# A change to a kernel

A Trainium2 kernel in Tile for eight cores. Each change is traced through the code before it is run; then its result is given, and at the end why.

## The inputs

From the reference program:

~~~python
D_MODEL = 1024
BATCH = 1
SEQ = 1024
DEPTH = 1
SB_HEAD_DIM = 64
SB_WIDTH = D_MODEL // 4
SB_HEADS = SB_WIDTH // SB_HEAD_DIM
SB_BLOCK = 128
DN_HEAD_DIM = 128
DN_WIDTH = D_MODEL // 2
DN_HEADS = DN_WIDTH // DN_HEAD_DIM
DN_CONV = 4
DN_CHUNK = 64
HG_VAL_DIM = 64
HG_KEY_DIM = 64
HG_WIDTH = D_MODEL // 4
HG_HEADS = HG_WIDTH // HG_VAL_DIM
HG_KEY_WIDTH = HG_HEADS * HG_KEY_DIM
HG_CHUNK = 16
D_MIX = SB_WIDTH + DN_WIDTH + HG_WIDTH
SPLIT_SIZES = (SB_WIDTH, SB_WIDTH, SB_WIDTH,
               3 * DN_WIDTH, DN_WIDTH, DN_HEADS, DN_HEADS,
               HG_KEY_WIDTH, HG_KEY_WIDTH, HG_WIDTH, HG_WIDTH)
D_IN_PROJ = sum(SPLIT_SIZES)
D_FF = -(-8 * D_MODEL // (3 * 256)) * 256
EPS = 1e-6
kernel_name = "hybrid_sb_gdn_hgrn2_trunk"
_drawn_inputs = setup_float32
def setup_float32(seed: int = 0) -> dict:
    key = jax.random.key(0)
    ks = jax.random.split(key, 20)
    f32 = jnp.float32
    def gain(k, shape):
        return 1.0 + 0.02 * jax.random.normal(k, shape, f32)
    dt = jnp.exp(jax.random.uniform(ks[6], (DEPTH, DN_HEADS), f32, math.log(1e-3), math.log(1e-1)))
    return {
        "x": jax.random.normal(ks[0], (BATCH, SEQ, D_MODEL), f32),
        "norm1": gain(ks[1], (DEPTH, D_MODEL)),
        "w_in": jax.random.normal(ks[2], (DEPTH, D_MODEL, D_IN_PROJ), f32) * D_MODEL ** -0.5,
        "sb_gain": gain(ks[3], (DEPTH, SB_HEAD_DIM)),
        "dn_conv": jax.random.normal(ks[4], (DEPTH, DN_CONV, 3 * DN_WIDTH), f32) * DN_CONV ** -0.5,
        "dn_a_log": jnp.log(jax.random.uniform(ks[5], (DEPTH, DN_HEADS), f32, 1.0, 16.0)),
        "dn_dt_bias": dt + jnp.log(-jnp.expm1(-dt)),
        "dn_gain": gain(ks[7], (DEPTH, DN_HEAD_DIM)),
        "hg_lb_logits": 0.1 * jax.random.normal(ks[8], (DEPTH, HG_KEY_WIDTH), f32),
        "hg_gain": gain(ks[9], (DEPTH, HG_VAL_DIM)),
        "w_out": jax.random.normal(ks[10], (DEPTH, D_MIX, D_MODEL), f32) * D_MIX ** -0.5,
        "norm2": gain(ks[11], (DEPTH, D_MODEL)),
        "w_gate": jax.random.normal(ks[12], (DEPTH, D_MODEL, D_FF), f32) * D_MODEL ** -0.5,
        "w_up": jax.random.normal(ks[13], (DEPTH, D_MODEL, D_FF), f32) * D_MODEL ** -0.5,
        "w_down": jax.random.normal(ks[14], (DEPTH, D_FF, D_MODEL), f32) * D_FF ** -0.5,
        "final_norm": gain(ks[15], (D_MODEL,)),
    }
def setup_float32(seed=0):
    import zlib
    import numpy as np
    out = dict(_drawn_inputs(seed))
    spreads = {}
    factors = {'norm1': 3.024,
     'sb_gain': 5.097,
     'dn_gain': 7.365,
     'hg_gain': 8.0,
     'norm2': 4.456,
     'final_norm': 2.861}
    for name, (base, spread) in spreads.items():
        noise = np.random.default_rng([zlib.crc32(name.encode()), seed]).standard_normal(out[name].shape)
        drawn = base * np.exp(spread * noise) if base else spread * noise
        out[name] = __import__('jax').numpy.asarray(drawn.astype(out[name].dtype))
    for name, factor in factors.items():
        out[name] = (out[name] * factor).astype(out[name].dtype)
    return out
def setup_inputs():
    return {k: jnp.asarray(v).astype(jnp.bfloat16) for k, v in setup_float32(0).items()}
~~~

## The kernel

This version passes the check below. Parts that the changes do not touch are left out, as marked.

~~~python
import numpy as np
import ml_dtypes
import concourse.bass as bass
from concourse import mybir
from concourse.kernels.custom_comms.mesh import (
    tile_mesh_allgather_device,
    tile_mesh_alltoall_device,
)
F32 = mybir.dt.float32
BF = mybir.dt.bfloat16
AF = mybir.ActivationFunctionType
OP = mybir.AluOpType
AX = mybir.AxisListType
EPS = 1e-6
LE = "natural_log_exp_and_others"
# ... lines 16 to 22 left out
def _tables():
    i = np.arange(128)
    t = {}
    t["ident"] = np.eye(128)
    t["tri"] = (i[:, None] <= i[None, :]).astype(np.float64)
    t["negm"] = np.where(i[None, :] >= i[:, None], 0.0, -1e30)
    lm = []
    for s in LEVELS:
        m = np.zeros((128, 128))
        blk = i // (2 * s)
        sec = (i // s) % 2
# ... lines 34 to 40 stand in the diff
    for s in LOW:
        if s == 0:
            hm.append((ps[:, None] == a[None, :]).astype(np.float64))
        else:
            hm.append(((ps[:, None] // (2 * s) == a[None, :] // (2 * s)) & ((ps[:, None] // s) % 2 == 0)
                       & ((a[None, :] // s) % 2 == 1)).astype(np.float64))
    t["hmask"] = np.concatenate(hm, 1)
    t["bmask"] = (i[:, None] // 32 == i[None, :] // 32).astype(np.float64)
    return t
def kernel(tc, ins, outs):
    nc = tc.nc
    V, S, G, T, SP = nc.vector, nc.scalar, nc.gpsimd, nc.tensor, nc.sync
    act = S.activation
# ... lines 54 to 58 left out
    st = ExitStack()
    with st:
        pers = st.enter_context(tc.sbuf_pool(name="pers", bufs=1))
        psum = st.enter_context(tc.psum_pool(name="psum", bufs=1))
        def P(shape, dt, name, pool=pers):
            return pool.tile(shape, dt, name=name)
        def pp(dt=F32):
            return psum.tile([128, 512 if dt == F32 else 1024], dt, name="pp", tag="pp", bufs=4)
        def pq(dt=F32):
            return psum.tile([128, 1024 if dt == F32 else 2048], dt, name="pq", tag="pq", bufs=2)
        ident = P([128, 128], BF, "ident")
# ... lines 70 to 73 left out
        d_id = nc.inline_tensor(tabs["ident"].astype(ml_dtypes.bfloat16), name="c_id")
# ... lines 75 to 78 left out
        sbm = cst_b[:, 448:576]
        hmask = cst_b[:, 576:768]
        bmask = cst_b[:, 768:896]
        eps = P([128, 1], F32, "eps")
        V.memset(eps[:], EPS)
        one1 = P([128, 1], BF, "one1")
        V.memset(one1[:], 1.0)
        S.preload_act_table_set(LE)
# ... lines 87 to 91 left out
        send = P([128, 8, 128], BF, "send")
        recv = P([128, 8, 128], BF, "recv")
        gmul = P([128, 8, 128], BF, "gmul")
        n12c = P([128, 16], F32, "n12c")
        n1c, n2c = n12c[:, 0:8], n12c[:, 8:16]
        gains = P([128, 256], BF, "gains")
# ... lines 98 to 104 stand in the diff
        wz = P([128, 8, 768], BF, "wz", phAB)
        hTo = P([128, 8, 128], BF, "hTo", phAB)
        x_all = P([128, 8, 1024], BF, "x_all", phAB)
# ... lines 108 to 115 stand in the diff
        def ldw(j):
            off = SP.snap(A[j] + 64 * r4 + sel * (B[j] - A[j]) + 64 * selr)
            SP.dma_start(out=w6[:, :, 64 * j:64 * (j + 1)], in_=win_v[:, :, bass.ds(off, 64)])
        S.dma_start(out=ident[:], in_=d_id[:, :])
        S.dma_start(out=n12[0:8, :], in_=ins["norm1"][0, :].rearrange("(k p) -> k p", p=128))
        S.dma_start(out=n12[8:16, :], in_=ins["norm2"][0, :].rearrange("(k p) -> k p", p=128))
# ... lines 122 to 137 left out
        SP.dma_start(out=scal[:, 0:1], in_=ins["dn_a_log"][0:1, bass.ds(r4, 1)].broadcast_to([128, 1]))
        SP.dma_start(out=scal[:, 1:2], in_=ins["dn_dt_bias"][0:1, bass.ds(r4, 1)].broadcast_to([128, 1]))
# ... lines 140 to 151 left out
        for c in range(3):
            cs = slice(512 * c, 512 * c + 512)
# ... lines 154 to 160 left out
        tile_mesh_alltoall_device(tc, recv[:], send[:], replica_groups=GROUP)
        with tc.manual_schedule(engines=ENG):
            _post(nc, tc, dict(locals()))
def norm_scale(E, ss, rstd, n_el):
    act = E["act"]
    act(rstd, ss, AF.Ln, bias=E["eps"][:], scale=1.0 / n_el)
    act(rstd, rstd, AF.Exp, scale=-0.5)
def _phase_a(nc, tc, E, dn, hook):
    V, S, G, T = nc.vector, nc.scalar, nc.gpsimd, nc.tensor
    act, pp, ident = E["act"], E["pp"], E["ident"]
    x_all, hT, w6, wab, n12c, n1c = E["x_all"], E["hT"], E["w6"], E["wab"], E["n12c"], E["n1c"]
    pool = E["apool"]
    pt = pp(BF)
    T.transpose(pt[:, 0:16], E["n12"][:, :], ident[0:16, 0:16])
    V.tensor_copy(n12c[:], pt[:, 0:16])
# ... lines 176 to 200 stand in the diff
        if 1 <= n < 9:
            norm_scale(E, ss[n - 1][:], ss[n - 1][:], 1024)
            trans(n - 1)
        if n >= 2:
            evac(n - 2)
        if n == 1:
            for j in range(6):
                fold(j)
                if dn and j == 1:
# ... lines 210 to 217 stand in the diff
    G.tensor_tensor(E["hTo"][:], E["hT"][:, :, bass.ds(gpid * 128, 128)],
# ... lines 219 to 234 stand in the diff
    def fin():
# ... lines 236 to 251 stand in the diff
    recv, gmul, w_out_t, x_own, n2c = E["recv"], E["gmul"], E["w_out_t"], E["x_own"], E["n2c"]
    wg_t, wu_t, P = E["wg_t"], E["wu_t"], E["P"]
    phC = E["st"].enter_context(tc.sbuf_pool(name="phC", bufs=1))
    wg2 = P([128, 8, 1280], BF, "wg2", phC)
# ... lines 256 to 259 left out
    for c in range(0, 1280, 512):
        cs, gs = slice(c, min(1280, c + 512)), slice(1536 + c, min(2816, 2048 + c))
# ... lines 262 to 267 left out
    SP.dma_start(out=fin_g[:], in_=ins["final_norm"].rearrange("(a c) -> a c", a=1).broadcast_to([128, 1024]))
    mix = P([128, 8, 128], BF, "mix", phC)
    mixT = P([128, 8, 128], BF, "mixT", phC)
    ptt = pp(BF)
    for h in range(2):
        ks = slice(4 * h, 4 * h + 4)
        V.tensor_tensor(mix[:, ks, :], recv[:, ks, :], gmul[:, ks, :], OP.mult)
# ... lines 275 to 283 left out
        ps = pp()
# ... lines 285 to 311 left out
    for c in range(6):
# ... lines 313 to 322 left out
        sg = phC.tile([128, 512], F32, name="sg", tag="sg", bufs=2)
# ... lines 324 to 334 left out
    for hf in range(2):
        cs = slice(512 * hf, 512 * hf + 512)
        for j in range(22):
            T.matmul(dps[:, cs], ffT[:, j, :], wd_t[:, j, cs], start=j == 0, stop=j == 21)
        V.tensor_tensor(x2[:, cs], dps[:, cs], x1[:, cs], OP.add)
        act(junk2[:, cs], x2[:, cs], AF.Square, accum_out=ss3[:, hf:hf + 1])
    V.tensor_tensor(ss3[:, 2:3], ss3[:, 0:1], ss3[:, 1:2], OP.add)
    norm_scale(E, ss3[:, 2:3], ss3[:, 3:4], 1024)
    fin = P([128, 1024], BF, "fin", phC)
    V.scalar_tensor_tensor(fin[:], x2[:], ss3[:, 3:4], fin_g[:], OP.mult, OP.mult)
    every = w_out_t
    tile_mesh_allgather_device(tc, every[:], fin[:], "R p c -> S p R c", replica_groups=GROUP)
    ov = E["out"][0].rearrange("(r p) c -> p r c", p=128)
    for r in range(8):
        (SP if r % 2 == 0 else S).dma_start(out=ov[:, r, :], in_=every[:, r, :])
def _sb_hg(nc, tc, E):
    V, S, G, T = nc.vector, nc.scalar, nc.gpsimd, nc.tensor
    act = S.activation
    pp, pq = E["pp"], E["pq"]
    hT, w6, ident, identf = E["hT"], E["w6"], E["ident"], E["identf"]
    sbm, hmask, bmask, eps = E["sbm"], E["hmask"], E["bmask"], E["eps"]
    send = E["send"]
    with tc.sbuf_pool(name="shp", bufs=1) as pool, tc.manual_schedule(engines=ENG):
        def P(shape, dt, name):
# ... lines 359 to 430 stand in the diff
            qv = qq[:].rearrange("p (b h s) -> p b h s", h=2, s=s)
            kv = kk_[:].rearrange("p (b h s) -> p b h s", h=2, s=s)
# ... lines 433 to 438 stand in the diff
                V.tensor_tensor(dv[:, :, 1, :], bv[:, :, 1, :], mid, OP.subtract)
# ... lines 440 to 460 stand in the diff
        V.tensor_copy(St[0][:], kvp[0:64, 0:64])
        G.tensor_copy(Sbf[0:64, 1, :], St[0][:])
        for c in range(1, 4):
# ... lines 464 to 471 stand in the diff
        for c in range(3):
# ... lines 473 to 489 stand in the diff
                for j in range(3):
                    s = LOW[3 * g3 + j]
                    for c in range(4):
                        for a in range(4):
                            ts = slice(128 * c + 32 * a, 128 * c + 32 * a + 32)
                            if s == 0:
                                l_, r_ = kk_[r, ts], qq[r, ts]
                            else:
                                l_ = r_ = lv[s, "flat"][r, ts]
                            T.matmul(lo[32 * a:32 * a + 32, 128 * j + 32 * c:128 * j + 32 * c + 32], l_, r_,
                                     start=True, stop=True)
                V.tensor_tensor(prod[:, 3 * g3:3 * g3 + 3, :].rearrange("p l (c t) -> p l c t", c=4),
# ... lines 502 to 507 stand in the diff
            V.tensor_tensor(ST[:, 4 * hh:4 * hh + 4, :].rearrange("p c (a t) -> p c a t", a=4),
                            red[:, 0:128].rearrange("p (c t) -> p c t", c=4).unsqueeze(2).broadcast_to([128, 4, 4, 32]),
                            bmask.rearrange("p (a t) -> p a t", a=4).unsqueeze(1).broadcast_to([128, 4, 4, 32]), OP.mult)
            act(ST[0:64, 4 * hh:4 * hh + 4, 64:128], hi[0:64, 0:256].rearrange("p (c t) -> p c t", c=4), AF.Copy)
# ... lines 512 to 586 stand in the diff
    pp, pq = E["pp"], E["pq"]
    hT, w6, wab, cvr, scal = E["hT"], E["w6"], E["wab"], E["cvr"], E["scal"]
    ident, tri, negm, lmask, eps, one1 = (E[k] for k in ("ident", "tri", "negm", "lmask", "eps", "one1"))
    send = E["send"]
    with tc.sbuf_pool(name="dnp", bufs=1) as pool, tc.manual_schedule(engines=ENG):
        def P(shape, dt, name, tag=None):
            return pool.tile(shape, dt, name=name, tag=tag or name)
        E["apool"] = pool
# ... lines 595 to 601 stand in the diff
                T.matmul(ps[:], w6[:, k, 128 * slot[j]:128 * slot[j] + 128], hT[:, k, 512 * half:512 * half + 512],
                         start=k == 0, stop=k == 7)
                if k % step == step - 1 and k < 7:
                    yield
            dst = pre[j][:, 3 + 512 * half:3 + 512 * half + 512]
            if eng is V:
                V.tensor_copy(dst, ps[:])
            else:
                act(dst, ps[:], AF.Copy)
        pk0 = proj(1, 0, S, 2)
        _phase_a(nc, tc, E, True, lambda n: next(pk0, None))
        run = lambda gen: [None for _ in gen]
        pt = pp(BF)
        T.transpose(pt[:, 0:12], cvr[:, :], ident[0:12, 0:12])
        cw = P([128, 12], F32, "cw")
        V.tensor_copy(cw[:], pt[:, 0:12])
        dg = P([128, 12, 128], BF, "dg")
        abp = pp()
# ... lines 620 to 626 stand in the diff
        sc32 = P([128, 2], F32, "sc32")
        V.tensor_copy(sc32[:], scal[:])
        xa = P([128, 8], F32, "xa")
        V.tensor_scalar(xa[:], abv[:, 0, :], sc32[:, 1:2], None, OP.add)
        ea = P([128, 8], F32, "ea")
        V.scalar_tensor_tensor(ea[:], xa[:], -1.0, xa[:], OP.mult, OP.min)
        act(ea[:], ea[:], AF.Exp)
        act(ea[:], ea[:], AF.Ln, bias=1.0)
        act(sc32[:, 0:1], sc32[:, 0:1], AF.Exp)
        beta = P([128, 8], F32, "beta")
        act(beta[:], abv[:, 1, :], AF.Exp, scale=-1.0)
        V.tensor_scalar(sc32[:, 0:1], sc32[:, 0:1], -1.0, None, OP.mult)
        V.scalar_tensor_tensor(ea[:], xa[:], 0.0, ea[:], OP.max, OP.add)
# ... lines 640 to 642 left out
        G.tensor_copy(grow[:], gg[:].unsqueeze(2).broadcast_to([128, 8, 128]))
        for j in (2, 0):
            for t in range(4):
                c = 4 * j + t
                G.tensor_tensor(dg[:, c, :], ident[:], cw[:, c:c + 1].broadcast_to([128, 128]), OP.mult)
        V.tensor_scalar(beta[:], beta[:], 1.0, None, OP.add)
# ... lines 649 to 651 left out
        idb = ident[:].unsqueeze(1).broadcast_to([128, 8, 128])
# ... lines 653 to 655 left out
        G.memset(mh[:], -0.5)
        Qz = [P([128, 8, 128], BF, "Qz%d" % i) for i in range(4)]
        for i in range(4):
            G.memset(Qz[i][:], 0.0)
        sil = P([128, 2, 1024], BF, "sil")
        sst = P([128, 16], F32, "sst")
        def conv(j, half, step=4):
            ps = pp()
            for t in range(4):
                T.matmul(ps[:], dg[:, 4 * j + t, :], pre[j][:, 512 * half + t:512 * half + t + 512], start=t == 0, stop=t == 3)
                if t % step == step - 1 and t < 3:
                    yield
            cs = slice(512 * half, 512 * half + 512)
            if j == 0:
                act(sil[:, j, cs], ps[:], AF.Silu)
            else:
                sgk = pool.tile([128, 512], F32, name="sgk", tag="sgk", bufs=2)
                act(sgk[:], ps[:], AF.Exp, scale=-1.0)
                act(sgk[:], sgk[:], AF.Ln, bias=1.0)
# ... lines 675 to 681 stand in the diff
                V.tensor_tensor(sq[:, cs], sil[:, j, cs], sil[:, j, cs], OP.mult)
                for c in range(4):
                    n = 4 * half + c
# ... lines 685 to 698 stand in the diff
                V.scalar_tensor_tensor(Em[:, n, :], rowb[:, 128 * n:128 * n + 128], gc[:, n:n + 1], negm,
                                       OP.subtract, OP.min)
            act(Em[:, 4 * h:4 * h + 4, :], Em[:, 4 * h:4 * h + 4, :], AF.Exp)
        erow = P([128, 1024], BF, "erow")
        act(erow[:], rowb[:], AF.Exp)
        sumsq(1)
# ... lines 705 to 710 left out
        G.tensor_tensor(rk[:], ssk, mh[:], OP.pow)
# ... lines 712 to 714 left out
        V.tensor_tensor(kds[:], glast[:], gc[:], OP.subtract)
        cd = P([128, 8], F32, "cd")
        act(cd[:], glast[:], AF.Exp)
        egc = P([128, 8], F32, "egc")
        act(egc[:], gc[:], AF.Exp)
        act(kds[:], kds[:], AF.Exp)
        S.preload_act_table_set("silu_and_others")
        XP, YP = pq(), pq()
        for g in range(2):
            T.matmul(XP[:, 512 * g:512 * g + 512], ident[:], X[:, 4 * g:4 * g + 4, :], start=True, stop=False,
                     skip_group_check=True)
        N = P([128, 8, 128], BF, "N")
        for g in range(2):
            ps = pp()
            for c in range(4):
                n = 4 * g + c
                kc = sil[:, 1, 128 * n:128 * n + 128]
                T.matmul(ps[:, 128 * c:128 * c + 128], kc, kc, start=True, stop=True)
            for c in range(4):
# ... lines 734 to 741 stand in the diff
        V.tensor_scalar(egc[:], egc[:], -1.0, None, OP.mult)
        irk = P([128, 8], F32, "irk")
        V.tensor_tensor(irk[:], ssk, rk[:], OP.mult)
# ... lines 745 to 747 left out
        def level(li, g):
            s = LEVELS[li]
            Q = Qz[li % 4]
            v1 = lambda t, n, h: t[:, n, :].rearrange("p (b h s) -> p b h s", h=2, s=s)[:, :, h, :]
            v4 = lambda t, h: t[:, 4 * g:4 * g + 4, :].rearrange("p n (b h s) -> p (n b) h s", h=2, s=s)[:, :, h, :]
            pv = lambda t, n, h: t[:, 128 * n:128 * n + 128].rearrange("p (b h s) -> p b h s", h=2, s=s)[:, :, h, :]
            pv4 = lambda t, h: t[:, 512 * g:512 * g + 512].rearrange("p (b h s) -> p b h s", h=2, s=s)[:, :, h, :]
            q1 = pp()
            for c in range(4):
                n = 4 * g + c
                T.matmul(q1[:, 64 * c:64 * c + 64].rearrange("p (b s) -> p b s", s=s), N[:, n, :], v1(X, n, 0),
                         start=True, stop=True)
            msk = lmask[:, 64 * li:64 * li + 64]
            if s == 64:
                V.tensor_tensor(v4(Q, 0), q1[:, 0:256].rearrange("p (n s) -> p n s", n=4),
                                msk.unsqueeze(1).broadcast_to([128, 4, 64]), OP.mult)
            else:
                V.tensor_tensor(Q[:, 4 * g:4 * g + 4, :].rearrange("p n (b h s) -> p n b h s", h=2, s=s)[:, :, :, 0, :],
                                q1[:, 0:256].rearrange("p (n b s) -> p n b s", n=4, s=s),
                                msk.rearrange("p (b s) -> p b s", s=s).unsqueeze(1).broadcast_to([128, 4, 64 // s, s]),
                                OP.mult)
            yield
            if li < 6:
                for n in range(4 * g, 4 * g + 4):
                    T.matmul(pv(XP, n, 0), Y[:, n, :], v1(Q, n, 0), start=False, stop=False, skip_group_check=True)
                act(v4(X, 0), pv4(XP, 0), AF.Copy)
            for n in range(4 * g, 4 * g + 4):
                T.matmul(pv(YP, n, 1), Q[:, n, :], v1(Y, n, 1), start=False, stop=False, skip_group_check=True)
            if g == 1:
                act(v4(Y, 1), pv4(YP, 1), AF.Copy)
            else:
                V.tensor_copy(v4(Y, 1), pv4(YP, 1))
# ... lines 780 to 812 left out
        qdec = P([128, 8, 128], BF, "qdec", "dg")
        def fills():
# ... lines 815 to 818 left out
            G.tensor_tensor(VK[:, :, 0:128], Vt[:], b8(irk[:]), OP.mult)
            for half in range(2):
                yield from proj(0, half, S, 4)
                yield
            for half in range(2):
                yield from conv(0, half, 2)
                yield
            sumsq(0)
            yield
            G.tensor_tensor(qdec[:], sil[:, 0, :].rearrange("p (n c) -> p n c", n=8),
# ... lines 829 to 833 left out
        fl = fills()
        for li in range(7):
            lg = [level(li, g) for g in range(2)]
            next(lg[0])
# ... lines 838 to 849 stand in the diff
        UW = P([128, 8, 256], BF, "UW", "g4")
        PT = P([128, 8, 128], BF, "PT", "pre0")
        RT = P([128, 8, 128], BF, "RT", "pre1")
        def uw(n):
            ps = pp()
            T.matmul(ps[:, 0:256], Y[:, n, :], VK[:, n, :], start=True, stop=True)
            act(UW[:, n, :], ps[:, 0:256], AF.Copy, scale=brk[:, n:n + 1])
        def prt(n):
            ps = pp()
            T.matmul(ps[:, 0:256], UW[:, n, 128:256], KA[:, n, :], start=True, stop=True)
            V.tensor_copy(PT[:, n, :], ps[:, 0:128])
            V.tensor_tensor(RT[:, n, :], ps[:, 128:256], qdec[:, n, :], OP.add)
# ... lines 862 to 866 left out
        S.preload_act_table_set(LE)
        Sf = [P([128, 128], F32, "Sf%d" % i) for i in range(2)]
        Sb = P([128, 8, 128], BF, "Sb", "pre2")
        OPS = pq()
        sso = P([128, 8], F32, "sso")
# ... lines 872 to 874 left out
        for n in range(8):
            oc = slice(128 * n, 128 * n + 128)
            if n < 7:
                ps = pp()
                T.matmul(ps[:, 0:128], KA[:, n, 0:128], UW[:, n, 0:128], start=True, stop=n == 0)
                if n > 0:
                    T.matmul(ps[:, 0:128], PT[:, n, :], Sb[:, n, :], start=False, stop=True)
                    V.scalar_tensor_tensor(Sb[:, n + 1, :], Sf[(n + 1) % 2][:], cd[:, n:n + 1], ps[:, 0:128], OP.mult, OP.add)
                    V.scalar_tensor_tensor(Sf[n % 2][:], Sf[(n + 1) % 2][:], cd[:, n:n + 1], ps[:, 0:128], OP.mult, OP.add)
                else:
                    V.tensor_copy(Sb[:, 1, :], ps[:, 0:128])
                    V.tensor_copy(Sf[0][:], ps[:, 0:128])
            T.matmul(OPS[:, oc], KA[:, n, 128:256], UW[:, n, 0:128], start=True, stop=n == 0)
            if n > 0:
# ... lines 889 to 901 stand in the diff
~~~

## The check

Each version is built for the chip and then run in the instruction-level simulator with its race detector on. The run must end, and the outputs must be finite and agree with the reference within bounds. A version can fail by a data race, a semaphore race, a deadlock, NaN or inf, wrong values, a read of memory that it has not written, or a refusal by the build. The simulator fills memory that was never written with NaN and refuses most reads of bytes that still belong to an earlier tile. Tile gives a tile its slot at its first write; tiles of one tag take their slots in the order in which the code first writes them, while other ready work may be reordered; a deadlock over slots is found when the kernel is built.

## Change 1, to the kernel above

~~~diff
--- before.py
+++ after.py
@@ -34,7 +34,7 @@
         m[(blk[:, None] == blk[None, :]) & (sec[:, None] == 1) & (sec[None, :] == 0)] = -1.0
         lm.append(m[:, sec == 0])
     t["lmask"] = np.concatenate(lm, 1)
-    t["sbm"] = (i[None, :] < i[:, None]).astype(np.float64)
+    t["sbm"] = np.where(i[None, :] < i[:, None], 0.0, -1e30)
     a = np.arange(32)
     ps = i % 32
     hm = []
@@ -98,7 +98,7 @@
         ab = ExitStack()
         phAB = ab.enter_context(tc.sbuf_pool(name="phAB", bufs=1))
         hT = P([128, 8, 1024], BF, "hT", phAB)
-        w6 = P([128, 8, 448], BF, "w6", phAB)
+        w6 = P([128, 8, 384], BF, "w6", phAB)
         wab = P([128, 8, 2], BF, "wab", phAB)
         cvr = P([12, 128], BF, "cvr", phAB)
         scal = P([128, 2], BF, "scal", phAB)
@@ -108,8 +108,8 @@
         r4 = spid % 4
         sel = spid // 4
         selr = sel * r4
-        A = [2824, 3080, 0, 512, 3336, 256]
-        B = [1280, 1344, 768, 832, 1792, 1856]
+        A = [0, 256, 3080, 2824, 512, 3336]
+        B = [1280, 1344, 1792, 1856, 768, 832]
         win_v = w_in[0].rearrange("(k p) c -> p k c", p=128)
         def ldx(n):
             SP.dma_start(out=x_all[:, n, :], in_=x[0, 128 * n:128 * (n + 1), :])
@@ -176,25 +176,36 @@
     bc = lambda n: n1c.unsqueeze(2).broadcast_to([128, 8, n])
     def fold(j):
         sl = w6[:, :, 64 * j:64 * j + 64]
+        if j == 1 and not dn:
+            for d in range(2):
+                G.tensor_tensor(E["kkd"][:, :, 64 * d:64 * d + 64], sl, bc(64), OP.mult)
+            return
         G.tensor_tensor(sl, sl, bc(64), OP.mult)
     ss = [pool.tile([128, 1], F32, name="ss", tag="ss", bufs=8) for _ in range(8)]
     ptts = {}
     def square(n):
         src = x_all[:, n, :]
         if n in (3, 6):
-            jv = pool.tile([128, 1024], BF, name="jv", tag="jv", bufs=1)
+            jv = pool.tile([128, 1024], BF, name="jv", tag="wT", bufs=2)
             V.scalar_tensor_tensor(jv[:], src, 1.0, src, OP.mult, OP.mult, accum_out=ss[n][:])
         else:
-            junk = pool.tile([128, 1024], BF, name="junk", tag="junk", bufs=1)
+            junk = pool.tile([128, 1024], BF, name="junk", tag="wT", bufs=2)
             act(junk[:], src, AF.Square, accum_out=ss[n][:])
     def trans(n):
         hh = pool.tile([128, 1024], BF, name="hh", tag="hh", bufs=2)
-        V.tensor_scalar(hh[:], x_all[:, n, :], ss[n][:], None, OP.mult)
+        if n in (2, 5):
+            G.tensor_scalar(hh[:], x_all[:, n, :], ss[n][:], None, OP.mult)
+        else:
+            V.tensor_scalar(hh[:], x_all[:, n, :], ss[n][:], None, OP.mult)
         ptts[n] = pp(BF)
         for k in range(8):
             T.transpose(ptts[n][:, 128 * k:128 * k + 128], hh[:, 128 * k:128 * k + 128], ident[:])
     def evac(n):
-        V.tensor_copy(hT[:, :, 128 * n:128 * n + 128], ptts[n][:].rearrange("p (k t) -> p k t", k=8))
+        src = ptts[n][:].rearrange("p (k t) -> p k t", k=8)
+        if n in (4, 7):
+            act(hT[:, :, 128 * n:128 * n + 128], src, AF.Copy)
+        else:
+            V.tensor_copy(hT[:, :, 128 * n:128 * n + 128], src)
     for n in range(10):
         if n < 8:
             square(n)
@@ -210,8 +221,6 @@
                     G.tensor_tensor(wab[:], wab[:], bc(2), OP.mult)
         if n >= 6:
             hook(n)
-    if not dn:
-        G.tensor_copy(w6[:, :, 384:448], w6[:, :, 320:384])
 def _hto(nc, E):
     G = nc.gpsimd
     gpid = G.partition_id()
@@ -219,16 +228,17 @@
                     E["n1c"].unsqueeze(2).broadcast_to([128, 8, 128]), OP.mult)
 def _gate_parts(nc, E):
     V, T = nc.vector, nc.tensor
-    act, pp, hTo, wz, gmul, gains = E["act"], E["pp"], E["hTo"], E["wz"], E["gmul"], E["gains"]
+    act, pq, hTo, wz, gmul, gains = E["act"], E["pq"], E["hTo"], E["wz"], E["gmul"], E["gains"]
     ez = E["apool"].tile([128, 768], F32, name="ez", tag="ez")
     st = {}
     def mm(k):
         if k == 0:
-            st["z"], st["g"] = pp(), pp()
-        T.matmul(st["z"][:, :], hTo[:, k, :], wz[:, k, 0:512], start=k == 0, stop=k == 7)
+            t = pq()
+            st["z"], st["g"] = t[:, 0:512], t[:, 512:1024]
+        T.matmul(st["z"], hTo[:, k, :], wz[:, k, 0:512], start=k == 0, stop=k == 7)
         T.matmul(st["g"][:, 0:256], hTo[:, k, :], wz[:, k, 512:768], start=k == 0, stop=k == 7)
     def acts():
-        act(ez[:, 0:512], st["z"][:], AF.Exp, scale=-1.0)
+        act(ez[:, 0:512], st["z"], AF.Exp, scale=-1.0)
         act(ez[:, 512:768], st["g"][:, 0:256], AF.Exp, scale=-1.0)
         act(ez[:], ez[:], AF.Ln, bias=1.0)
         act(ez[:], ez[:], AF.Exp, scale=-1.0)
@@ -236,16 +246,10 @@
         V.tensor_copy(gmul[:, 0:4, 0:64], gains[:, 0:64].unsqueeze(1).broadcast_to([128, 4, 64]))
         V.tensor_tensor(gmul[:, 0:4, 64:128], ez[:, 512:768].rearrange("p (h c) -> p h c", h=4),
                         gains[:, 64:128].unsqueeze(1).broadcast_to([128, 4, 64]), OP.mult)
-        V.tensor_tensor(ez[:, 0:512], st["z"][:], ez[:, 0:512], OP.mult)
+        V.tensor_tensor(ez[:, 0:512], st["z"], ez[:, 0:512], OP.mult)
         V.tensor_tensor(gmul[:, 4:8, :], ez[:, 0:512].rearrange("p (h c) -> p h c", h=4),
                         gains[:, 128:256].unsqueeze(1).broadcast_to([128, 4, 128]), OP.mult)
     return mm, acts, fin
-def _gates(nc, E):
-    mm, acts, fin = _gate_parts(nc, E)
-    for k in range(8):
-        mm(k)
-    acts()
-    fin()
 def _post(nc, tc, E):
     V, S, G, T, SP = nc.vector, nc.scalar, nc.gpsimd, nc.tensor, nc.sync
     act, pp, pq, ident, ins = E["act"], E["pp"], E["pq"], E["ident"], E["ins"]
@@ -359,72 +363,133 @@
             return pool.tile(shape, dt, name=name)
         f512 = lambda nm: pool.tile([128, 512], F32, name=nm, tag="f512", bufs=4)
         E["apool"] = pool
-        _phase_a(nc, tc, E, False, lambda n: None)
+        zer = P([128, 1], F32, "zer")
+        V.memset(zer[:], 0.0)
+        sbq = P([128, 512], BF, "sbq")
+        kkd = P([128, 8, 128], BF, "kkd")
+        E["kkd"] = kkd
+        kk = P([128, 1024], BF, "kk")
+        early = {}
+        def sq_mm(hh, k):
+            if k == 0 and hh == 0:
+                early["sq"] = pp()
+            T.matmul(early["sq"][64 * hh:64 * hh + 64, :], w6[:, k, 0:64], hT[:, k, 512 * hh:512 * hh + 512],
+                     start=k == 0, stop=k == 7)
+            if k == 7:
+                act(sbq[64 * hh:64 * hh + 64, :], early["sq"][64 * hh:64 * hh + 64, :], AF.Copy)
+        def kk_mm(half, k):
+            if k == 0:
+                early["kk"] = pp()
+            T.matmul(early["kk"][:], kkd[:, k, :], hT[:, k, 512 * half:512 * half + 512], start=k == 0, stop=k == 7)
+            if k == 7:
+                act(kk[:, 512 * half:512 * half + 512], early["kk"][:], AF.Copy)
+        def hook(n):
+            if n < 8:
+                for k in range(4 * (n - 6), 4 * (n - 5)):
+                    sq_mm(0, k)
+            else:
+                for k in range(4 * (n - 8), 4 * (n - 7)):
+                    kk_mm(0, k)
+        _phase_a(nc, tc, E, False, hook)
         _hto(nc, E)
-        hq_ps, hf_ps, sq_ps = pp(), pp(), pp()
-        for ps, slot in ((hf_ps, 1), (hq_ps, 0), (sq_ps, 2)):
+        S.preload_act_table_set("sigmoid_and_others")
+        kps = {}
+        def zsig(i):
+            hh = i // 4
+            L = 128 * (i + 1)
+            r = slice(64 * hh, 64 * hh + 64)
+            z = pq()
+            qs = sbq[r, 128 * (i % 4):128 * (i % 4) + 128]
+            for c0 in range(0, L, 512):
+                c1 = min(L, c0 + 512)
+                T.matmul(z[:, c0:c1], qs, kk[r, c0:c1], start=True, stop=False, skip_group_check=True)
+            T.matmul(z[:, L - 128:L], ident[:], sbm, start=False, stop=True, skip_group_check=True)
+            kps[i] = P([128, L], F32, "kp%d" % i)
+            act(kps[i][:], z[:, 0:L], AF.Sigmoid, scale=-0.125)
+        wts = {}
+        def scan(i):
+            L = 128 * (i + 1)
+            Pt = pool.tile([128, 1026], F32, name="Pt", tag="Pt", bufs=2)
+            G.memset(Pt[:, L:L + 1], 1.0)
+            V.tensor_tensor_scan(Pt[:, 0:L][:, ::-1], kps[i][:][:, ::-1], zer[:].broadcast_to([128, L]), 1.0,
+                                 OP.mult, OP.add)
+            wts[i] = pool.tile([128, 1024], BF, name="wt", tag="hh", bufs=2)
+            G.tensor_tensor(wts[i][:, 0:L], Pt[:, 1:L + 1], Pt[:, 0:L], OP.subtract)
+        def tr(i):
+            L = 128 * (i + 1)
+            pw = pp(BF)
+            for j in range(i + 1):
+                T.transpose(pw[:, 128 * j:128 * j + 128], wts[i][:, 128 * j:128 * j + 128], ident[:])
+            wT = pool.tile([128, 1024], BF, name="wT", tag="wT", bufs=2)
+            act(wT[:, 0:L], pw[:, 0:L], AF.Copy)
+            wts[i] = wT
+        def pv(i):
+            for j in range(i + 1):
+                T.matmul(obank[:, 64 * i:64 * i + 64], wts[i][:, 128 * j:128 * j + 128], VI[:, j, 0:64],
+                         start=j == 0, stop=j == i)
+        def proj(slot):
+            ps = pp()
             for k in range(8):
                 for hh in range(2):
                     T.matmul(ps[64 * hh:64 * hh + 64, :], w6[:, k, 64 * slot:64 * slot + 64],
                              hT[:, k, 512 * hh:512 * hh + 512], start=k == 0, stop=k == 7)
+            return ps
+        for k in range(8):
+            sq_mm(1, k)
+        zsig(3)
+        for k in range(8):
+            kk_mm(1, k)
+        scan(3)
+        zsig(7)
+        scan(7)
+        hf_ps = proj(2)
+        kk_ = P([128, 512], BF, "kk_")
+        act(kk_[:], hf_ps[:], AF.Sigmoid, scale=-1.0)
+        zsig(6)
+        hq_ps = proj(3)
+        eq = f512("eq")
+        act(eq[:], hq_ps[:], AF.Sigmoid)
+        scan(6)
+        for i in (5, 4, 2, 1, 0):
+            zsig(i)
+        S.preload_act_table_set(LE)
+        qq = P([128, 512], BF, "qq")
+        V.tensor_tensor(qq[:], hq_ps[:], eq[:], OP.mult)
         t1 = f512("t1")
         act(t1[:], hf_ps[:], AF.Abs)
         act(t1[:], t1[:], AF.Exp, scale=-1.0)
         act(t1[:], t1[:], AF.Ln, bias=1.0)
+        scan(5)
         logf = P([128, 512], F32, "logf")
         V.scalar_tensor_tensor(logf[:], hf_ps[:], 0.0, t1[:], OP.min, OP.subtract)
-        eq = f512("eq")
-        act(eq[:], hq_ps[:], AF.Exp, scale=-1.0)
-        act(eq[:], eq[:], AF.Ln, bias=1.0)
-        act(eq[:], eq[:], AF.Exp, scale=-1.0)
-        kd = f512("kd")
-        V.tensor_tensor(kd[:], logf[:], hf_ps[:], OP.subtract)
-        kk_ = P([128, 512], BF, "kk_")
-        act(kk_[:], kd[:], AF.Exp)
-        zer = P([128, 1], F32, "zer")
-        V.memset(zer[:], 0.0)
         b = P([128, 512], F32, "b")
         for c in range(4):
             cs = slice(128 * c, 128 * c + 128)
             V.tensor_tensor_scan(b[:, cs], logf[:, cs], zer[:].broadcast_to([128, 128]), 0.0, OP.add, OP.add)
-        qq = P([128, 512], BF, "qq")
-        V.tensor_tensor(qq[:], hq_ps[:], eq[:], OP.mult)
-        sbq = P([128, 512], BF, "sbq")
-        act(sbq[:], sq_ps[:], AF.Copy)
-        kk = P([128, 1024], BF, "kk")
-        for half in range(2):
-            ps = pp()
-            for k in range(8):
-                T.matmul(ps[:], w6[:, k, 320:448], hT[:, k, 512 * half:512 * half + 512], start=k == 0, stop=k == 7)
-            act(kk[:, 512 * half:512 * half + 512], ps[:], AF.Copy)
         VI = P([128, 8, 128], BF, "VI")
         for g in range(2):
             ps = pp()
             for n in range(4):
                 for k in range(8):
                     T.matmul(ps[:, 128 * n:128 * n + 128], hT[:, k, 128 * (4 * g + n):128 * (4 * g + n) + 128],
-                             w6[:, k, 192:320], start=k == 0, stop=k == 7)
+                             w6[:, k, 256:384], start=k == 0, stop=k == 7)
             act(VI[:, 4 * g:4 * g + 4, :], ps[:].rearrange("p (n c) -> p n c", n=4), AF.Copy)
+        obank = pq()
+        tr(3)
         bc = b[:].rearrange("p (c t) -> p c t", t=128)
         last = bc[:, :, 127:128]
         d = f512("d")
         V.tensor_tensor(d[:].rearrange("p (c t) -> p c t", t=128), last.broadcast_to([128, 4, 128]), bc, OP.subtract)
-        e = pool.tile([128, 512], BF, name="e", tag="e", bufs=3)
+        e = pool.tile([128, 512], BF, name="e", tag="e", bufs=2)
         act(e[:], d[:], AF.Exp)
         kend = P([128, 512], BF, "kend")
-        G.tensor_tensor(kend[:], kk_[:], e[:], OP.mult)
-        e = pool.tile([128, 512], BF, name="e", tag="e", bufs=3)
-        act(e[:], b[:], AF.Exp)
-        qdec = P([128, 512], BF, "qdec")
-        G.tensor_tensor(qdec[:], qq[:], e[:], OP.mult)
-        dec = P([128, 4], F32, "dec")
-        act(dec[:].unsqueeze(2), last, AF.Exp)
+        V.tensor_tensor(kend[:], kk_[:], e[:], OP.mult)
         lv = {}
-        for s in (64, 32, 16, 8, 4, 2, 1):
+        def level(s):
             bv = b[:].rearrange("p (b h s) -> p b h s", h=2, s=s)
             nb = 256 // s
             mid = bv[:, :, 0, s - 1:s].broadcast_to([128, nb, s])
-            e = pool.tile([128, 512], BF, name="e", tag="e", bufs=3)
+            e = pool.tile([128, 512], BF, name="e", tag="e", bufs=2)
             ev = e[:].rearrange("p (b h s) -> p b h s", h=2, s=s)
             t = P([128, 512], BF, "lv%d" % s)
             tv = t[:].rearrange("p (b h s) -> p b h s", h=2, s=s)
@@ -433,6 +498,7 @@
             if s == 1:
                 act(ev[:, :, 1, :], logf[:].rearrange("p (b h s) -> p b h s", h=2, s=1)[:, :, 1, :], AF.Exp)
                 G.tensor_copy(tv[:, :, 0, :], kv[:, :, 0, :])
+                G.tensor_tensor(tv[:, :, 1, :], qv[:, :, 1, :], ev[:, :, 1, :], OP.mult)
             else:
                 d = f512("d")
                 dv = d[:].rearrange("p (b h s) -> p b h s", h=2, s=s)
@@ -440,21 +506,41 @@
                 V.tensor_tensor(dv[:, :, 0, :], mid, bv[:, :, 0, :], OP.subtract)
                 act(e[:], d[:], AF.Exp)
                 G.tensor_tensor(tv[:, :, 0, :], kv[:, :, 0, :], ev[:, :, 0, :], OP.mult)
-            G.tensor_tensor(tv[:, :, 1, :], qv[:, :, 1, :], ev[:, :, 1, :], OP.mult)
+                G.tensor_tensor(tv[:, :, 1, :], qv[:, :, 1, :], ev[:, :, 1, :], OP.mult)
             lv[s] = tv
             lv[s, "flat"] = t
-        _gates(nc, E)
+        level(16)
+        level(8)
+        pv(3)
+        tr(7)
+        level(4)
+        level(2)
+        level(1)
+        e = pool.tile([128, 512], BF, name="e", tag="e", bufs=2)
+        act(e[:], b[:], AF.Exp)
+        qdec = P([128, 512], BF, "qdec")
+        V.tensor_tensor(qdec[:], qq[:], e[:], OP.mult)
+        dec = P([128, 4], F32, "dec")
+        act(dec[:].unsqueeze(2), last, AF.Exp)
+        scan(4)
+        pv(7)
+        tr(6)
+        level(64)
+        level(32)
         ptk = pp(BF)
         for c in range(4):
             T.transpose(ptk[:, 128 * c:128 * c + 128], kend[:, 128 * c:128 * c + 128], ident[:])
         kendT = P([128, 512], BF, "kendT")
         act(kendT[:], ptk[:, 0:512], AF.Copy)
+        pv(6)
         kvp = pp()
         for hh in range(2):
             for c in range(4):
                 T.matmul(kvp[64 * hh:64 * hh + 64, 64 * c:64 * c + 64],
                          kendT[:, 128 * c + 64 * hh:128 * c + 64 * hh + 64], VI[:, 4 * hh + c, 64:128],
                          start=True, stop=True)
+        scan(2)
+        tr(5)
         Sbf = P([128, 8, 64], BF, "Sbf")
         G.memset(Sbf[:], 0.0)
         St = [P([64, 64], F32, "St%d" % i) for i in range(4)]
@@ -464,8 +550,10 @@
             V.scalar_tensor_tensor(St[c][:], St[c - 1][:], dec[0:64, c:c + 1], kvp[0:64, 64 * c:64 * c + 64], OP.mult, OP.add)
             if c < 3:
                 G.tensor_copy(Sbf[0:64, c + 1, :], St[c][:])
+        pv(5)
         shp = pp()
         T.matmul(shp[64:128, 0:64], identf, St[3][:], start=True, stop=True)
+        scan(1)
         Sh = [P([128, 64], F32, "Sh%d" % i) for i in range(4)]
         V.tensor_copy(Sh[0][64:128, :], shp[64:128, 0:64])
         G.tensor_copy(Sbf[64:128, 4, :], Sh[0][64:128, :])
@@ -473,17 +561,11 @@
             V.scalar_tensor_tensor(Sh[c + 1][64:128, :], Sh[c][64:128, :], dec[64:128, c:c + 1],
                                    kvp[64:128, 64 * c:64 * c + 64], OP.mult, OP.add)
             G.tensor_copy(Sbf[64:128, 5 + c, :], Sh[c + 1][64:128, :])
+        scan(0)
+        gmm, gacts, gfin = _gate_parts(nc, E)
         ST = P([128, 8, 128], BF, "ST")
-        sig_pre = []
         for hh in range(2):
             r = slice(64 * hh, 64 * hh + 64)
-            hi = pp()
-            for c in range(4):
-                T.matmul(hi[0:64, 64 * c:64 * c + 64], lv[64][r, c, 0, :], lv[64][r, c, 1, :], start=True, stop=True)
-            for c in range(4):
-                for u in range(2):
-                    T.matmul(hi[64 * u:64 * u + 32, 256 + 32 * c:288 + 32 * c], lv[32][r, 2 * c + u, 0, :],
-                             lv[32][r, 2 * c + u, 1, :], start=True, stop=True)
             prod = pool.tile([128, 6, 128], BF, name="prod", tag="prod", bufs=2)
             for g3 in range(2):
                 lo = pp()
@@ -502,6 +584,19 @@
                                 lo[:, 0:384].rearrange("p (l c t) -> p l c t", l=3, c=4),
                                 hmask[:, 96 * g3:96 * g3 + 96].rearrange("p (l t) -> p l t", l=3).unsqueeze(2)
                                 .broadcast_to([128, 3, 4, 32]), OP.mult)
+            hi = pp()
+            for c in range(4):
+                T.matmul(hi[0:64, 64 * c:64 * c + 64], lv[64][r, c, 0, :], lv[64][r, c, 1, :], start=True, stop=True)
+            for c in range(4):
+                for u in range(2):
+                    T.matmul(hi[64 * u:64 * u + 32, 256 + 32 * c:288 + 32 * c], lv[32][r, 2 * c + u, 0, :],
+                             lv[32][r, 2 * c + u, 1, :], start=True, stop=True)
+            if hh == 0:
+                tr(4)
+                pv(4)
+            else:
+                tr(2)
+                pv(2)
             red = pp()
             for l in range(6):
                 T.matmul(red[:, 0:128], ident[:], prod[:, l, :], start=l == 0, stop=l == 5)
@@ -512,75 +607,28 @@
             for u in range(2):
                 act(ST[64 * u:64 * u + 32, 4 * hh:4 * hh + 4, 64 * u + 32:64 * u + 64],
                     hi[64 * u:64 * u + 32, 256:384].rearrange("p (c t) -> p c t", c=4), AF.Copy)
+        tr(1)
+        pv(1)
+        tr(0)
+        pv(0)
+        for k in range(8):
+            gmm(k)
         ops_ = pp()
         for n in range(8):
             c, hh = n % 4, n // 4
             T.matmul(ops_[:, 64 * n:64 * n + 64], ST[:, n, :], VI[:, n, 64:128], start=True, stop=False)
             T.matmul(ops_[:, 64 * n:64 * n + 64], qdec[:, 128 * c:128 * c + 128], Sbf[:, n, :], start=False, stop=True)
-        hgo = P([128, 512], F32, "hgo")
-        act(hgo[:], ops_[:], AF.Copy)
         ssx = P([128, 16], F32, "ssx")
-        def sumsq(src, lo):
+        for src, lo in ((obank[:, 0:512], 0), (ops_[:], 8)):
             sq = f512("sq")
             act(sq[:], src, AF.Square)
             V.tensor_reduce(ssx[:, lo:lo + 8], sq[:].rearrange("p (n c) -> p n c", n=8), axis=AX.X, op=OP.add)
-        sumsq(hgo[:], 0)
-        obank = pp()
-        tiles = {}
-        sbt = {}
-        def stage_a(i):
-            hh = i // 4
-            L = 128 * (i + 1)
-            r = slice(64 * hh, 64 * hh + 64)
-            z = pq()
-            qs = sbq[r, 128 * (i % 4):128 * (i % 4) + 128]
-            for c0 in range(0, L, 512):
-                c1 = min(L, c0 + 512)
-                T.matmul(z[:, c0:c1], qs, kk[r, c0:c1], start=True, stop=True)
-            kp = pool.tile([128, 1024], F32, name="kp", tag="kp", bufs=2)
-            sg = pool.tile([128, 1024], BF, name="sgm", tag="sgm", bufs=2)
-            act(kp[:, 0:L], z[:, 0:L], AF.Sigmoid, scale=-0.125)
-            act(sg[:, 0:L], z[:, 0:L], AF.Sigmoid, scale=0.125)
-            sbt[i] = (kp, sg)
-        def stage_b(i):
-            L = 128 * (i + 1)
-            kp, sg = sbt[i]
-            dg = slice(L - 128, L)
-            V.scalar_tensor_tensor(kp[:, dg], sbm, 1.0, kp[:, dg], OP.is_lt, OP.max)
-            G.tensor_tensor(sg[:, dg], sg[:, dg], sbm, OP.mult)
-            Pt = pool.tile([128, 1026], BF, name="Pt", tag="Pt", bufs=2)
-            G.memset(Pt[:, L + 1:L + 2], 1.0)
-            V.tensor_tensor_scan(Pt[:, 1:L + 1][:, ::-1], kp[:, 0:L][:, ::-1], zer[:].broadcast_to([128, L]), 1.0,
-                                 OP.mult, OP.add)
-            wt = pool.tile([128, 1024], BF, name="wt", tag="hh", bufs=2)
-            V.tensor_tensor(wt[:, 0:L], sg[:, 0:L], Pt[:, 2:L + 2], OP.mult)
-            pw = pp(BF)
-            for j in range(i + 1):
-                T.transpose(pw[:, 128 * j:128 * j + 128], wt[:, 128 * j:128 * j + 128], ident[:])
-            sbt[i] = pw
-        def stage_c(i):
-            L = 128 * (i + 1)
-            wT = pool.tile([128, 1024], BF, name="wT", tag="wT", bufs=2)
-            act(wT[:, 0:L], sbt[i][:, 0:L], AF.Copy)
-            for j in range(i + 1):
-                T.matmul(obank[:, 64 * i:64 * i + 64], wT[:, 128 * j:128 * j + 128], VI[:, j, 0:64],
-                         start=j == 0, stop=j == i)
-        order = [7, 6, 5, 4, 3, 2, 1, 0]
-        for u in range(10):
-            if u < 8:
-                stage_a(order[u])
-            if u == 7:
-                S.preload_act_table_set(LE)
-            if 1 <= u < 9:
-                stage_b(order[u - 1])
-            if u >= 2:
-                stage_c(order[u - 2])
-        sumsq(obank[:], 8)
-        act(ssx[:], ssx[:], AF.Ln, bias=eps[:], scale=1.0 / 64)
-        act(ssx[:], ssx[:], AF.Exp, scale=-0.5)
-        for src, lo in ((hgo, 0), (obank, 8)):
-            V.tensor_tensor(send[:, :, 64 - 8 * lo:128 - 8 * lo], src[:].rearrange("p (n c) -> p n c", n=8),
+            act(ssx[:, lo:lo + 8], ssx[:, lo:lo + 8], AF.Ln, bias=eps[:], scale=1.0 / 64)
+            act(ssx[:, lo:lo + 8], ssx[:, lo:lo + 8], AF.Exp, scale=-0.5)
+            V.tensor_tensor(send[:, :, 8 * lo:8 * lo + 64], src.rearrange("p (n c) -> p n c", n=8),
                             ssx[:, lo:lo + 8].unsqueeze(2).broadcast_to([128, 8, 64]), OP.mult)
+        gacts()
+        gfin()
 def _dn(nc, tc, E):
     V, S, G, T = nc.vector, nc.scalar, nc.gpsimd, nc.tensor
     act = S.activation
@@ -595,7 +643,7 @@
         pre = [P([128, 1032], BF, "pre%d" % j) for j in range(3)]
         for j in range(3):
             G.memset(pre[j][:, 0:3], 0.0)
-        slot = {1: 0, 0: 1, 2: 2}
+        slot = {1: 0, 2: 1, 0: 2}
         def proj(j, half, eng, step):
             ps = pp()
             for k in range(8):
@@ -620,7 +668,7 @@
         for n in range(8):
             for k in range(8):
                 T.matmul(abp[:, 2 * n:2 * n + 2], hT[:, k, 128 * n:128 * n + 128], wab[:, k, :], start=k == 0, stop=k == 7)
-        run(proj(1, 1, S, 8))
+        run(proj(1, 1, V, 8))
         abv = abp[:, 0:16].rearrange("p (n j) -> p j n", j=2)
         for t in range(4):
             V.tensor_scalar(dg[:, 4 + t, :], ident[:], cw[:, 4 + t:5 + t], None, OP.mult)
@@ -675,7 +723,7 @@
                 act(sgk[:], sgk[:], AF.Exp, scale=-1.0)
                 V.tensor_tensor(sil[:, j, cs], ps[:], sgk[:], OP.mult)
         def sumsq(j):
-            sq = pool.tile([128, 1024], BF, name="sq", tag="jv", bufs=1)
+            sq = pool.tile([128, 1024], BF, name="sq", tag="wT", bufs=2)
             sp = pp()
             for half in range(2):
                 cs = slice(512 * half, 512 * half + 512)
@@ -685,14 +733,16 @@
                     T.matmul(sp[:, n:n + 1], sq[:, 128 * n:128 * n + 128], one1[:], start=True, stop=True)
             V.tensor_scalar(sst[:, 8 * j:8 * j + 8], sp[:, 0:8], EPS, None, OP.add)
         run(conv(1, 0))
-        run(conv(1, 1))
         gcp = pp()
         T.matmul(gcp[:, 0:8], tri, gg[:], start=True, stop=True)
         gc = P([128, 8], F32, "gc")
         V.tensor_copy(gc[:], gcp[:, 0:8])
+        run(conv(1, 1))
         rowb = pq()
         for n in range(8):
             T.matmul(rowb[:, 128 * n:128 * n + 128], grow[:, n, :], tri, start=True, stop=True)
+        run(proj(2, 0, S, 8))
+        run(proj(2, 1, S, 8))
         Em = P([128, 8, 128], F32, "Em")
         for h in range(2):
             for n in range(4 * h, 4 * h + 4):
@@ -734,8 +784,6 @@
                 n = 4 * g + c
                 V.scalar_tensor_tensor(N[:, n, :], ps[:, 128 * c:128 * c + 128], brk2[:, n:n + 1], Em[:, n, :],
                                        OP.mult, OP.mult)
-        run(proj(2, 0, S, 8))
-        run(proj(2, 1, S, 8))
         for g in range(2):
             T.matmul(YP[:, 512 * g:512 * g + 512], ident[:], X[:, 4 * g:4 * g + 4, :], start=True, stop=False,
                      skip_group_check=True)
@@ -838,12 +886,14 @@
             next(lg[1])
             if li < 3:
                 next(fl, None)
-            next(fl, None)
+            if li < 6:
+                next(fl, None)
             for g in range(2):
                 next(lg[g], None)
             if li < 3:
                 G.memset(Qz[li % 4][:], 0.0)
-            next(fl, None)
+            if li < 5:
+                next(fl, None)
         run(fl)
         _hto(nc, E)
         gmm, gacts, gfin = _gate_parts(nc, E)
@@ -889,13 +939,14 @@
                 T.matmul(OPS[:, oc], RT[:, n, :], Sb[:, n, :], start=False, stop=True)
             gmm(n)
             act(jk[:], OPS[:, oc], AF.Square, accum_out=sso[:, n:n + 1])
-            if n in (3, 6, 7):
-                lo = {3: 0, 6: 4, 7: 7}[n]
-                ns = slice(lo, n + 1)
+            if n >= 6:
+                lo = {6: 0, 7: 6}[n]
+                hi = {6: 6, 7: 8}[n]
+                ns = slice(lo, hi)
                 V.scalar_tensor_tensor(sso[:, ns], sso[:, ns], 1.0 / 128, ssq[:, ns], OP.mult, OP.add)
                 act(sso[:, ns], sso[:, ns], AF.Ln)
                 act(sso[:, ns], sso[:, ns], AF.Exp, scale=-0.5)
-                V.tensor_tensor(send[:, ns, :], OPS[:, 128 * lo:128 * n + 128].rearrange("p (n c) -> p n c", c=128),
-                                sso[:, ns].unsqueeze(2).broadcast_to([128, n + 1 - lo, 128]), OP.mult)
+                V.tensor_tensor(send[:, ns, :], OPS[:, 128 * lo:128 * hi].rearrange("p (n c) -> p n c", c=128),
+                                sso[:, ns].unsqueeze(2).broadcast_to([128, hi - lo, 128]), OP.mult)
         gacts()
         gfin()
~~~

### Trace

1. Diff hunks in order.
- `sbm` becomes an additive 0/-1e30 mask. `w6` shrinks from 448 to 384 columns, and `A`/`B` are permuted.
- `_phase_a`: fold 1 writes `kkd`; `jv`/`junk` move to tag `wT` (2 slots); two `hh` multiplies go to GpSimd; two evacuations go to ScalarE; the `w6` copy is removed.
- `_gate_parts`: one `pq` tile replaces two `pp` tiles; `_gates` is removed.
- `_sb_hg`: early `sq_mm`/`kk_mm`; `zsig`, `scan`, `tr`, `pv` replace the stages. Tags: `Pt` F32 x2, `hh` x2, `wT` x2, `e` x2, `pp` x4, `pq` x2.
- `_sb_hg` tail: `hgo` is gone, and `obank` moves to `pq`.
- `_dn`: `slot` map, `proj(2)` moved up, `sumsq` tag, fewer `next(fl)`, output groups 0:6 and 6:8.

2. Weight columns. From `SPLIT_SIZES`: sb q/k/v at 0/256/512, dn qkv at 768, hg q/f/v at 2824/3080/3336. The new `A` gives slots sbq, sbk, f, q, sbv, hv. `w6[:, k, 0:64]` is sbq, `proj(2)` is f, `proj(3)` is q, and `256:384` is sbv then hv. `B` gives k, v, q pairs, matching `{1: 0, 2: 1, 0: 2}`. The columns agree.

3. `kkd`: is it written before `kk_mm` reads it? `E["kkd"] = kkd` precedes `_phase_a`, and fold 1 at n=1 fills columns 0:64 and 64:128 for all eight k. First read is at n=8. The unscaled `w6` slot 1 has no printed reader in this branch.

4. Hook. n=6 runs k 0..3 of `sq_mm(0)`, n=7 runs 4..7; n=8 and 9 do the same for `kk_mm(0)`. They need `hT` columns 0:512, and evac(3) came at n=5. Second halves run after the loop. In `early["sq"]`, rows 0:64 and 64:128 are different quadrants, so the second `start` leaves the first half's bits alone. At n=8 the live `pp` tiles are at most ptts 6, ptts 7, sq and kk: four.

5. Mask through the PE. For i=4, L=640: `start=True` on 0:512 and 512:640 (two banks), then ident times `sbm` on 512:640 with `start=False`. Bits there are set, so it adds. For i=3 the mask adds on 384:512 of bank 0, also set. -1e30 is finite in bf16 and F32. Scaled by -0.125 it is 1.25e29, so sigmoid saturates to 1. Could the 64-row and 128-row matmuls collide? Their row groups overlap, and the Trainium skill's tensor-engine page says matmuls start and complete in program order; the row-tile hazard concerns different row tiles writing one bank at the same time. `cst_b`'s type is set in left-out lines.

6. Scan arithmetic. `Pt[:, L:L+1]` is 1 and the reversed scan gives Pt[j] = product of kp from j to L-1. Pt[j+1]-Pt[j] = Pt[j+1](1-kp[j]), which is the old weight; masked entries give 0. F32 `Pt` keeps the difference accurate. i=7 touches column 1024 of 1026.

7. Slots of `hh`: does `scan(6)` deadlock? wt order is 3, 7, 6, 5, 4, 2, 1, 0 in two slots. GpSimd's subtraction for 6 waits for `tr(3)`, which is later in the code but on TensorE. TensorE reaches it after projections, `zsig` and `VI`, none needing later GpSimd work. VectorE meanwhile reaches `scan(5)`; `logf` follows it, so `hf_ps` stays held until then.

8. Does `tr(3)` get a `pp` tile then? The possible holder is `hf_ps`; `hq_ps` is freed by `qq`, which precedes `scan(5)` on VectorE, and the two `VI` banks are freed by ScalarE copies. With slots drawn from the free ones, `pw` has one. A strict rotation would put `pw` four tiles after `hf_ps`, in its slot; the allocator is a free pool, so this closes, with some risk.

9. wt 5 waits for `tr(7)`: TensorE needs `pv(3)` and a free `pp`, nothing from GpSimd's `level` work. wt 4 waits for `tr(6)`, after `pv(7)`, whose copy follows the exps of levels 16 and 8. wt 2 waits for `tr(5)`, after `kvp`; `kendT`'s copy follows levels 64 and 32, whose `e` slots need GpSimd work placed before `scan(2)`. Those are satisfiable.

10. The tightest point: wt 1 waits for `tr(4)`. The memset of `scan(0)` is behind that subtraction; suppose that `prod` has not read yet. TensorE issues lo, lo, hi, then pw for `tr(4)`: four `pp` tiles. `kvp` and `shp` were finished by the `Sh` operations, which precede `scan(0)` on VectorE, and pw 5 by a ScalarE copy. Four fit. `tr(4)` frees wt 4, then GpSimd goes on; `red` takes the slot that the ScalarE copy or `prod` frees. wt 0 waits for `tr(2)`, and VectorE is not held by it.

11. Other tags. `wT` i+2 needs `pv(i)`, issued earlier each time. Pt's third tile needs a subtraction already ahead on GpSimd. `e` with two slots: each has one VectorE or GpSimd reader before the reuse. `pq`: z tiles are read by Sigmoids before `obank`; then `obank` and the gate tile take the two slots.

12. Gates. z and g are columns 0:512 and 512:1024 of a `pq` tile: separate 2 KiB banks, so interleaved `start` groups do not disturb each other. In `_dn`, rowb, XP, YP, OPS and the gate tile follow one another; rowb ends at the copy into `glast`, and the level loop ends before OPS. Lines between are left out.

13. Tail. `obank` goes to send 0:64 and `ops_` to 64:128, as before. Each VectorE multiply has one PSUM input. `kk_` = sigmoid(-f) equals exp(logf - f). Copy is a filler function in every table set, so the sigmoid switch is safe.

14. `_dn`. `proj(2)` earlier writes `pre[2]` before any conv(2) could have read it in the old order. `run(fl)` drains skipped steps. At n=6, columns 0:768 and sso 0:6 are ready; n=7 covers 6:8.

15. Operands and space. ScalarE reads BF PSUM into SBUF, and GpSimd touches only SBUF; `G.tensor_scalar` with an SBUF [128,1] scalar meets no stated bar. Growth in `shp` pool with `w6`, before padding: kps 18432 + Pt 4104 + kkd 2048, less 12288 (kp, sgm), 4096 (jv, junk), 2048 (hgo), 1024 (e) and 1024 (w6): +4104 bytes. The total cannot be formed from the printed lines.

16. Weighing. No certain fault was found. The riskiest access is the `pp` tile of `tr(3)`, taken while `hf_ps` may still be held; `V.tensor_tensor(qq[:], hq_ps[:], eq[:], OP.mult)` ahead of `scan(5)` and the `VI` copies close it. A slot deadlock or lack of space is the remaining risk. The forecast is a pass.

Verdict before the run: it passes the check (chance of passing: 70 in 100).

### Result

The version passed the check.

## Why change 1 passed

A near version read memory that it had not written, or went out of bounds:

~~~text
concourse.bass_interp.WorkerFailure: Worker process crashed during simulation: 1 (exit code 1), 2 (exit code 1), 3 (exit code 1), 4 (exit code 1)
Worker 1 raised RuntimeError: Attempt to read data for sbuf tensor w6_131 (id: 22) accessed memory that's partially uninitialized
(The other workers' errors are in this exception's `raised`, and on stderr.)
~~~

From that version to this one (the hunks that bear on the fault; 8 others are left out):

~~~diff
--- before.py
+++ after.py
@@ -99,5 +99,5 @@
         phAB = ab.enter_context(tc.sbuf_pool(name="phAB", bufs=1))
         hT = P([128, 8, 1024], BF, "hT", phAB)
-        w6 = P([128, 8, 448], BF, "w6", phAB)
+        w6 = P([128, 8, 384], BF, "w6", phAB)
         wab = P([128, 8, 2], BF, "wab", phAB)
         cvr = P([12, 128], BF, "cvr", phAB)
@@ -177,4 +177,8 @@
     def fold(j):
         sl = w6[:, :, 64 * j:64 * j + 64]
+        if j == 1 and not dn:
+            for d in range(2):
+                G.tensor_tensor(E["kkd"][:, :, 64 * d:64 * d + 64], sl, bc(64), OP.mult)
+            return
         G.tensor_tensor(sl, sl, bc(64), OP.mult)
     ss = [pool.tile([128, 1], F32, name="ss", tag="ss", bufs=8) for _ in range(8)]
@@ -218,6 +222,4 @@
         if n >= 6:
             hook(n)
-    if not dn:
-        G.tensor_copy(w6[:, :, 384:448], w6[:, :, 320:384])
 def _hto(nc, E):
     G = nc.gpsimd
@@ -365,4 +367,6 @@
         V.memset(zer[:], 0.0)
         sbq = P([128, 512], BF, "sbq")
+        kkd = P([128, 8, 128], BF, "kkd")
+        E["kkd"] = kkd
         kk = P([128, 1024], BF, "kk")
         early = {}
@@ -377,5 +381,5 @@
             if k == 0:
                 early["kk"] = pp()
-            T.matmul(early["kk"][:], w6[:, k, 320:448], hT[:, k, 512 * half:512 * half + 512], start=k == 0, stop=k == 7)
+            T.matmul(early["kk"][:], kkd[:, k, :], hT[:, k, 512 * half:512 * half + 512], start=k == 0, stop=k == 7)
             if k == 7:
                 act(kk[:, 512 * half:512 * half + 512], early["kk"][:], AF.Copy)
~~~

The easiest break was the early key projection. `kk_mm(0, k)` now runs from `hook` at n = 8 and 9, inside the loop of `_phase_a`, and needs the key weights twice side by side. In this version `fold(1)`, called at n == 1, has GpSimd write both halves of `kkd` (columns 0:64 and 64:128, all eight k). The matmul reads `kkd[:, k, :]`, so all its bytes have a writer traced earlier, and Tile orders the read behind that write.

The near version kept `w6` at 448 columns and read `w6[:, k, 320:448]` from the same hook. The six loads fill 6 x 64 = 384 columns. Columns 384:448 were written only by `G.tensor_copy(w6[:, :, 384:448], w6[:, :, 320:384])`, placed after the loop, so the first read came before its writer in the code. The message says `w6_131` was "partially uninitialized" but names no instruction. `kk_mm` at n = 8 is the likely reader, with 64 of its 128 columns unwritten.

The earlier passing kernel held the same copy safely, because its hook was `lambda n: None` and its kk matmuls followed `_phase_a`. The deciding rule, that never-written bytes may as a rule not be read, comes from the check and the message.

On a chip. No chip run of this version is shown, and a pass in the simulator leaves that open.

The trace in hindsight. Step 3 decided it: `kkd` is filled at n = 1 and first read at n = 8. Its remark that `w6` slot 1 "has no printed reader in this branch" overlooks `fold(1)` itself, which reads that slot to fill `kkd`; no other printed line of the branch does.

Step 11 is false where it says of `e`, "each has one VectorE or GpSimd reader". Levels 64, 32, 16, 8, 4 and 2 each have two GpSimd multiplies reading `ev`. Reuse still waits for both, so the conclusion stands.

Recounted and right: the +4104 bytes of step 15, before padding, the four `pp` tiles of step 10, and the wt order of step 7.

Step 8 rested on the allocator being a free pool rather than a strict rotation. The pass shows that no slot deadlock arose there, and that space sufficed. Steps 5, 12 and 14 leaned partly on left-out lines.

To carry over. When matmuls are moved into a hook that runs inside an earlier loop, check that every column they read is written before that trip, including duplicates made by a copy after the loop.
